# A change to a kernel

A Trainium2 kernel in raw Bass. Each change is traced through the code before it is run; then its result is given, and at the end why.

## The inputs

From the reference program:

~~~python
D_MODEL = 1024
BATCH = 1
SEQ = 128
DEPTH = 1
DEC_BATCH = 1
DEC_SEQ = 1024
PAST_LEN = 256
GRID_W = 64
GLA_HEADS = 4
GLA_DV = (D_MODEL // 2) // GLA_HEADS
GLA_DK = GLA_DV // 2
GLA_GATE_RANK = 16
GLA_GATE_NORM = 16.0
GLA_CHUNK = 64
HEAD_DIM = 64
ATT_HEADS = (D_MODEL // 2) // HEAD_DIM
KV_HEADS = ATT_HEADS // 4
Q_BLOCK = 128
ROPE_THETA = 10000.0
ROPE_AXIS_PAIRS = HEAD_DIM // 4
N_EXPERTS = 32
TOP_K = 4
EXPERT_FF = D_MODEL
SWIGLU_LIMIT = 7.0
SWIGLU_ALPHA = 1.702
RMS_EPS = 1e-6
SPLIT_SIZES = (GLA_HEADS * GLA_DK, GLA_HEADS * GLA_DK, GLA_HEADS * GLA_DV, GLA_HEADS * GLA_DV,
               GLA_GATE_RANK, GLA_GATE_RANK,
               ATT_HEADS * HEAD_DIM, KV_HEADS * HEAD_DIM, KV_HEADS * HEAD_DIM)
D_IN = sum(SPLIT_SIZES)
D_MIX = GLA_HEADS * GLA_DV + ATT_HEADS * HEAD_DIM
kernel_name = "hybrid_gla_gqa_moe_diffusion_step"
~~~

The reference program's inputs, by name, type and shape:

~~~text
x_prompt: float32 [1, 128, 1024]
x_sample: float32 [1, 1024, 1024]
c: float32 [1, 1024]
cache_k: float32 [1, 1, 256, 2, 64]
cache_v: float32 [1, 1, 256, 2, 64]
state_gla_fwd: float32 [1, 1, 4, 64, 128]
state_gla_bwd: float32 [1, 1, 4, 64, 128]
c_ctx: float32 [1024]
w_ada: float32 [1, 1024, 6144]
b_ada: float32 [1, 6144]
norm_mix: float32 [1, 1024]
w_in: float32 [1, 1024, 2336]
w_gate_f: float32 [1, 16, 256]
b_gate_f: float32 [1, 256]
w_gate_b: float32 [1, 16, 256]
b_gate_b: float32 [1, 256]
gla_norm: float32 [1, 128]
q_norm: float32 [1, 64]
k_norm: float32 [1, 64]
w_out: float32 [1, 1024, 1024]
norm_ffn: float32 [1, 1024]
w_router: float32 [1, 1024, 32]
b_router: float32 [1, 32]
w_gu: float32 [1, 32, 1024, 2048]
b_gu: float32 [1, 32, 2048]
w_down: float32 [1, 32, 1024, 1024]
b_down: float32 [1, 32, 1024]
final_norm: float32 [1024]
~~~

## The kernel

This version passes the check below. Parts that the changes do not touch are left out, as marked.

~~~python
import math
import itertools
import concourse.bass as bass
from concourse import mybir
from contextlib import ExitStack, contextmanager
P = 128
class Chain:
    def __init__(self, eng, sem):
        self.eng, self.sem, self.base, self.n = eng, sem, 0, 0
    def start(self, base=0):
        self.base, self.n = base, 0
    def link(self, ins):
# ... lines 13 to 15 left out
def trunk_kernel(nc, t_in, t_out):
    F32, I32, U32 = mybir.dt.float32, mybir.dt.int32, mybir.dt.uint32
# ... lines 18 to 20 left out
    KT = DM // P
    NS = t_in["x_sample"].shape[1] // P
    NT = NS + 1
    TOK = NT * P
# ... lines 25 to 30 left out
    NE = t_in["w_router"].shape[2]
# ... lines 32 to 34 left out
    H = 512
    KEYS = (NS + NC) * P
    C_LR, C_QB, C_KB = 1536, 1568, 2080
    LISTW = TOK
    PADS = P
    UNIT = 64
    CHUNKS = 12
    EARLY = 6
    DELAY = 3
    MAX_UNITS = TOK * TOPK // UNIT + NE
# ... lines 45 to 59 left out
    def spread(row, n=P):
        return row.rearrange("(o n) -> o n", o=1).broadcast_to([n, row.shape[0]])
    ctx = ExitStack()
    with ctx:
# ... lines 64 to 67 left out
        def sem(name):
            if name not in sems:
                sems[name] = nc.alloc_semaphore(name=f"{name}_{stages[0]}")
            return sems[name]
# ... lines 72 to 91 left out
        def ar(at, n, rows=P, r0=0):
            assert at + n <= W
            return AR[r0:r0 + rows, at:at + n]
# ... lines 95 to 117 left out
        nw = ar(51616, 2 * HD)
        gn = ar(51744, DV)
        upper = ar(51872, P)
        ones = ar(52000, P)
        so = [52128]
        def sm(n, rows=P):
            so[0] += n
            assert so[0] <= 52736
            return ar(so[0] - n, n, rows)
        to = [52736]
        def kept(n, rows=P):
            to[0] += n
            return ar(to[0] - n, n, rows)
        ident = kept(P)
        identb = kept(P // 2).bitcast(BF)
        pickrow = kept(4 * UNIT // 2).bitcast(BF)
        RING_A = [r3(ar(4608 + 4096 * i, 4096), KT) for i in range(4)]
        crow = ar(0, P, 2 * KT)
        scT = kept(2 * KT)
        sgc = ar(144, 2 * KT)
        nrow = ar(512, DM)
        bias1 = ar(1536, 4 * H)
        scP1, sel1 = ar(3584, 32 * KT), ar(3840, 2)
        parts1 = [ar(47744 + H * n, H) for n in range(4)]
        braw = ar(40832, 2048, NE)
        bparts = [ar(at, 1024, NE).bitcast(BF) for at in (42880, 43904, 35200)]
        r4 = lambda ap: ap.rearrange("p (d q t) -> p d q t", d=2, q=2)
        kf = r3(ar(22400, NT * H), NT)
        UX = ar(27008, NT * H).rearrange("p (g u c) -> p g u c", g=NT, u=4)
# ... lines 147 to 157 stand in the diff
        seen = ar(50048, H).bitcast(I32)
        scP, sel, keep = ar(50688, 32 * KT), ar(50944, 2), ar(50948, H)
        osq = ar(40320, H)
        oattT = r3(ar(36224, 4 * TOK), 4)
        qst = ar(45184, H)
        pr = [ar(45696 + 2 * KEYS * i, 2 * KEYS) for i in range(2)]
        pT = [ar(at, 2 * KEYS) for at in (22400, 6144)]
        share = ar(24960, H)
        mx3, mx2, c_sum, c_share = ar(25472, 3), ar(25475, 2), ar(25477, NH), ar(25485, NH)
        zeros = ar(25600, P)
        kc = r3(ar(51460, NC * P), NC)
        w_out = r3(ar(27008, KT * DM), KT)
        mE = [[ar(3 * DM * c + DM * i, DM) for i in range(3)] for c in range(2)]
        xr = ar(41472, DM)
        mixs = ar(42496, H)
        x1 = ar(43520, DM)
        h2 = ar(44544, DM)
        mixT = [ar(45568, DM), ar(49984, DM)]
        h2T = ar(46592, DM)
        junkE = ar(47616, H).bitcast(mybir.dt.bfloat16)
        w_rt = r3(ar(48128, KT * NE), KT)
        h2s = ar(6144, DM).bitcast(BF)
        spares = r3(ar(51072, TOPK * NE), TOPK)
        iota, chosen, tokf = ar(51200, UNIT), ar(51264, UNIT), ar(51328, NT)
        padrow, first_row, gate0 = r3(ar(51340, 4), 2), ar(51344, 2), ar(51348, TOPK)
        SLOTS = 2 * CHUNKS
        slot = lambda p, c: 3584 + 2048 * ((5 + CHUNKS * p + c) % SLOTS)
        raw = [[ar(slot(p, c), 2048) for c in range(CHUNKS)] for p in range(2)]
        w_lo = [[ar(slot(p, c), 1024).bitcast(BF) for c in range(CHUNKS)] for p in range(2)]
# ... lines 187 to 219 left out
        listed, held, moved = kept(2).bitcast(I32), kept(2 * DELAY + 2), kept(2 * DELAY)
        present = kept(2).bitcast(I32)
        assert to[0] <= W
        def bank(b, n=H, off=0):
            return PS[:, b * H + off:b * H + off + n]
# ... lines 225 to 227 left out
        def wait(eng, sem_, value):
            eng.wait_ge(sem_, value)
            if not isinstance(value, int):
                eng.wait_ge(sem("ident_in"), 16)
        def settle(eng, steps):
            eng.sem_inc(sem(steps), 1)
        ADA1 = (2, 3, 0, 1)
        W_PIECES = ((C_LR, 32 + H), (C_KB, 2 * P), (0, H), (512, H), (1024, H))
        with stage("pads_out gate_w_in") as block:
# ... lines 237 to 242 left out
            def _(sp):
# ... lines 244 to 249 left out
                sp.dma_start(sel1, t_in["cond_sum"]).then_inc(sem("sel_in"), 16)
# ... lines 251 to 254 left out
                def load(g, slot, src_tile):
                    wait(sp, sem("x_transposed"), g - 1)
                    sp.dma_start(xs[slot], x_lat[ds(src_tile * P, P), :]).then_inc(sem(f"x_in{slot}"), 16)
                    wait(sp, sem("rotated"), g - 1)
                    sp.dma_start(rope[slot], t_in["rope"][ds(src_tile * P, P), :]).then_inc(sem(f"rope_in{slot}"), 16)
# ... lines 260 to 267 left out
                with sp.Fori(0, NS // 2 - 1) as i:
                    load(i * 2 + 2, 0, i * 2 + 1)
                    load(i * 2 + 3, 1, i * 2 + 2)
                load(NS, 0, NS - 1)
# ... lines 272 to 274 left out
            def _(act):
# ... lines 276 to 294 left out
                for i in range(2, 4):
                    for k, mods in enumerate((mAc, mA)):
                        act.wait_ge(sem("mod1_summed"), 2 * i + k + 1)
                        nc.scalar.activation(mods[1][:, ADA1[i] * H:(ADA1[i] + 1) * H], bank(6 + k), ACT.Copy).then_inc(sem("shift_kept"), 1)
                act.dma_start(list_d.rearrange("(p a) w -> p (a w)", p=P), t_in["list_pads"].rearrange("(p a) w -> p (a w)", p=P)).then_inc(sem("pads_out"), 16)
                def body(g, b, n, latent):
# ... lines 301 to 309 left out
                    nc.scalar.activation(lrs, bank(3, 32), ACT.Copy).then_inc(sem("lr_staged"), 1)
                    nc.scalar.activation(va[:, ds(g, 1), :], bank(3, P, 32 + P).unsqueeze(1), ACT.Copy).then_inc(sem("va_kept"), 1)
# ... lines 312 to 314 left out
                    nc.scalar.activation(hT[nb], PS[:, 0:DM], ACT.Copy).then_inc(sem("hT_ready"), 1)
                    wait(act, sem("proj_qk"), g + 1)
                    wait(act, sem("qk_transposed"), g)
                    nc.scalar.activation(qks, bank(4), ACT.Copy).then_inc(sem("qk_staged"), 1)
                    wait(act, sem("qk_transposed"), g + 1)
                    nc.scalar.activation(qkT[:, :, ds(g * P, P)], r3(bank(7), 4), ACT.Copy).then_inc(sem("qkT_kept"), 1)
# ... lines 321 to 324 left out
                    nc.scalar.activation(kaT[:, ds(g * P, P)], bank(7, P), ACT.Copy)
                    nc.scalar.activation(lrT[:, ds(g * P, P)], PS[0:32, 7 * H + P:7 * H + 2 * P], ACT.Copy).then_inc(sem("lrT_kept"), 1)
                act.wait_ge(sem("x_transposed"), 1)
                nc.scalar.activation(hT[0], PS[:, 0:DM], ACT.Copy).then_inc(sem("hT_ready"), 1)
                tiles(act, body)
            @block.gpsimd
            def _(pool):
# ... lines 332 to 334 left out
                nc.gpsimd.memset(ones, 1.0).then_inc(sem("const_set"), 1)
# ... lines 336 to 522 left out
        k_tile = lambda g: qkT[:, 2:4, g * P:(g + 1) * P]
        f_state = lambda g: S0[:, 0:2, :] if g == 1 else UX[:, g - 1, 0:2, :]
        b_state = lambda g: S0[:, 2:4, :] if g == NS else UX[:, g + 1, 2:4, :]
        steps_before = lambda g: max(2 * (g - 1) - 1 if g > 1 else 0, 2 * (NS - g) if g < NS else 0)
        z_bank = lambda i: (0, 1, 4, 5)[i % 4]
        o_bank = lambda s: 4 - 2 * (s % 2)
        u4 = lambda ap: ap.rearrange("p (u t) -> p u t", u=4)
        with stage("pads_out cache_in") as block:
            @block.sync
            def _(sp):
                sp.dma_start(keep, spread(t_in["keep"][0:H])).then_inc(sem("keep_in"), 16)
                for d, name in enumerate(("state_gla_fwd", "state_gla_bwd")):
                    for half in range(2):
                        sp.dma_start(S0[64 * half:64 * half + 64, 2 * d:2 * d + 2, :],
                                     t_in[name][0, 0].rearrange("(q h) k v -> h k q v", h=2)[half]).then_inc(sem("state_in"), 16)
                sp.dma_start(sel, t_in["cond_sum"]).then_inc(sem("sel_in"), 16)
                sp.dma_start(seen, t_in["seen"]).then_inc(sem("seen_in"), 16)
                def load(n):
                    if n >= 2:
                        sp.wait_ge(sem("ada_parted"), n - 1)
                    sp.dma_start(RING_B[n % 2], w_ada_v[:, :, (n + 4) * H:(n + 5) * H]).then_inc(sem(f"ada2_in{n % 2}"), 16)
                def rows(n):
                    if n >= 2:
                        sp.wait_ge(sem("mod2_ready"), n - 1)
                    sp.dma_start(brow2[n % 2], spread(t_in["b_ada"][0, (n + 4) * H:(n + 5) * H], 1)).then_inc(sem(f"brow2_in{n % 2}"), 16)
                    if n in (4, 5):
                        if n == 5:
                            sp.wait_ge(sem("mod2_ready"), 5)
                        sp.dma_start(nrow2, spread(t_in["norm_ffn"][0, (n - 4) * H:(n - 3) * H], 2)).then_inc(sem("nrow2_in"), 16)
# ... lines 552 to 561 stand in the diff
                    rows(n)
                    if n == 3:
                        sp.wait_ge(sem("added"), 1)
                        for d, name in enumerate(("new_sf", "new_sb")):
                            for half in range(2):
                                sp.dma_start(t_out[name][0, 0].rearrange("(q h) k v -> h k q v", h=2)[half],
                                             UX[64 * half:64 * half + 64, 0, 2 * d:2 * d + 2, :]).then_inc(sem("out_states"), 16)
                sp.wait_ge(sem("z_made"), NT)
                for a in range(NC):
                    sp.dma_start(kc[:, a, :], t_in["cache_k"][0, 0, a * P:(a + 1) * P].rearrange("s h d -> s (h d)")).then_inc(sem("cache_in"), 16)
                    sp.dma_start(va[:, NT + a, :], t_in["cache_v"][0, 0, a * P:(a + 1) * P].rearrange("s h d -> s (h d)")).then_inc(sem("cache_in"), 16)
                row_out(NADA - 2)
                row_out(NADA - 1)
                sp.wait_ge(sem("rows_out0"), 16 * NADA // 2)
                sp.wait_ge(sem("rows_out1"), 16 * NADA // 2)
                sp.wait_ge(sem("out_states"), 64)
                clear_past(sp)
            @block.scalar
            def _(act):
                own = Chain(act, sem("own_gla_act"))
                def size(i):
                    act.wait_ge(sem("z_made"), i + 1)
                    own.link(nc.scalar.activation(u4(ag[i]), u4(bank(z_bank(i))), ACT.Abs))
                    nc.scalar.activation(ag[i], ag[i], ACT.Exp, scale=-1.0).then_inc(sem("z_exp"), 1)
                def log(i):
                    act.wait_ge(sem("z_exp"), i + 1)
                    nc.scalar.activation(ag[i], ag[i], ACT.Ln, bias=1.0).then_inc(sem("ln_made"), 1)
                def grow(i):
                    g = FIRST[i]
                    act.wait_ge(sem("decay_made"), i + 1)
                    if i >= 2:
                        act.wait_ge(sem("kf_made"), i - 1)
                    nc.scalar.activation(ek[i % 2], Dt[i % 2], ACT.Exp, scale=-1.0 / 16).then_inc(sem("ek_made"), 1)
                    act.wait_ge(sem("qf_made"), i)
                    nc.scalar.activation(eq, Dt[i % 2], ACT.Exp, scale=1.0 / 16).then_inc(sem("eq_made"), 1)
                    nc.scalar.activation(vecs[:, :, :, g], vecs[:, :, :, g], ACT.Exp, scale=1.0 / 16).then_inc(sem("vecs_made"), 1)
                def keep_turned(i):
                    act.wait_ge(sem("kf_turned"), i + 1)
                    act.wait_ge(sem("sums_made"), i)
# ... lines 601 to 608 stand in the diff
                    act.wait_ge(sem("ada_summed"), n + 1)
                    if n >= 2:
                        act.wait_ge(sem(f"rows_out{n % 2}"), 16 * (n // 2))
                    nc.scalar.activation(mrow2[n % 2], bank(7)[0:2, :], ACT.Copy).then_inc(sem("mod2_ready"), 1)
                def square(s):
                    act.wait_ge(sem("gla_made"), s + 1)
                    act.wait_ge(sem("o_mean"), s)
                    for h in range(GH):
                        last = nc.scalar.activation(osq[:, h * P:(h + 1) * P], bank(o_bank(s) + h % 2, P, h // 2 * P), ACT.Square, accum_out=so4[:, h:h + 1])
                    last.then_inc(sem("o_squared"), 1)
                for i in range(3):
                    size(i)
                for i in range(3):
                    log(i)
                for i in range(NT):
                    grow(i)
                    if i + 3 < NT and i % 3 == 0:
                        size(i + 3)
                        size(i + 4)
                    if i + 4 < NT and i % 3 == 1:
                        size(i + 4)
                        for k in range(i + 2, i + 5):
                            log(k)
                    if i < NADA:
                        ada_keep(i)
                    keep_turned(i)
                    if i < NADA:
                        ada_row(i)
                for s in range(NT):
                    square(s)
# ... lines 639 to 644 stand in the diff
                nc.gpsimd.memset(sc_both[1], 0.0).then_inc(sem("sc_cleared"), 1)
                pool.wait_ge(sem("state_in"), 64)
                def decayed(i):
                    g = FIRST[i]
                    pool.wait_ge(sem("eq_made"), i + 1)
                    pool.wait_ge(sem("kf_made"), i + 1)
                    nc.gpsimd.tensor_tensor(k_tile(g), q_tile(g), r4(eq)[:, 1], ALU.mult).then_inc(sem("qf_b_made"), 1)
                    pool.wait_ge(sem("qf_b_made"), i + 1)
                    nc.gpsimd.tensor_tensor(q_tile(g), q_tile(g), r4(eq)[:, 0], ALU.mult).then_inc(sem("qf_made"), 1)
                def centred(s):
                    g = SECOND[s]
                    pool.wait_ge(sem("vecs_made"), FIRST.index(g) + 1)
                    pool.wait_ge(sem("stepped"), steps_before(g))
                    if s >= 3:
                        pool.wait_ge(sem("gla_made"), s - 1)
                    for d, state in enumerate((f_state(g), b_state(g))):
                        nc.gpsimd.tensor_tensor(Sc[s % 2][:, 2 * d:2 * d + 2, :], state, vecs[:, 2, 2 * d:2 * d + 2, g:g + 1].broadcast_to([P, 2, P]),
                                                ALU.mult).then_inc(sem("centred"), 1)
                for i in range(NT):
                    decayed(i)
                for s in range(NT):
                    if s == 0:
                        centred(1)
                    elif s + 1 < NT:
                        centred(s + 1)
                    pool.wait_ge(sem("o_mean"), s + 1)
                    nc.gpsimd.tensor_tensor(ro4, vo4, negh[:, 0:4], ALU.pow).then_inc(sem("o_rstd"), 1)
            @block.vector
            def _(dve):
# ... lines 674 to 677 left out
                def decay(i):
                    g = FIRST[i]
                    l, l4, p4 = ag[i], u4(ag[i]), u4(pre)
# ... lines 681 to 683 left out
                    own.link(nc.vector.tensor_tensor_scan(pre, keep, l, 0.0, ALU.mult, ALU.add))
# ... lines 685 to 715 left out
                def ada_scaled(n):
                    dve.wait_ge(sem("ada_summed"), n + 1)
# ... lines 718 to 720 left out
                def mask(s):
# ... lines 722 to 724 left out
                    nc.vector.tensor_copy(spare[:, 0:1], ones[:, 0:1])
# ... lines 726 to 765 left out
            def _(pe):
# ... lines 767 to 773 left out
                                                start=True, stop=True)
                    last.then_inc(sem("z_made"), 1)
                def turn(i):
                    g = FIRST[i]
                    pe.wait_ge(sem("kf_made"), i + 1)
                    pe.wait_ge(sem("kTM_made"), i)
                    for u in range(4):
                        last = nc.tensor.transpose(bank(2, P, u * P), kf[:, g, u * P:(u + 1) * P], ident)
                    last.then_inc(sem("kf_turned"), 1)
                def sums(i):
                    g = FIRST[i]
                    pe.wait_ge(sem("kTM_made"), i + 1)
                    pe.wait_ge(sem("added"), i)
                    for u in range(4):
                        for half in range(2):
                            h = 2 * (u % 2) + half
                            last = nc.tensor.matmul(bank(3, P, u * P)[64 * half:64 * half + 64], kTM[:, u * P + 64 * half:u * P + 64 * half + 64],
                                                    v_all[:, g, h * DV:(h + 1) * DV], start=True, stop=True)
                    last.then_inc(sem("sums_made"), 1)
                def ada_part(n):
                    pe.wait_ge(sem(f"ada2_in{n % 2}"), 16 * (n // 2 + 1))
                    pe.wait_ge(sem("part_kept"), n)
                    for jj in range(2):
                        for r in range(4):
                            j = 2 * r + jj
                            last = nc.tensor.matmul(bank(6)[32 * r:32 * r + 32], scP[:, j * 32:(j + 1) * 32], RING_B[n % 2][:, j, :],
                                                    start=(jj == 0), stop=(jj == 1))
                    last.then_inc(sem("ada_parted"), 1)
                def ada_sum(n):
# ... lines 803 to 810 stand in the diff
                    pe.wait_ge(sem("gla_masked"), 2 * s)
                    for u in range(4):
                        for half in range(2):
                            rows = slice(64 * half, 64 * half + 64)
                            last = nc.tensor.matmul(bank(half, P, u * P), kf[rows, g, u * P:(u + 1) * P], qkT[rows, u, g * P:(g + 1) * P],
                                                    start=True, stop=True)
                    last.then_inc(sem("gla_scored"), 1)
                def mix(s):
                    g = SECOND[s]
                    pe.wait_ge(sem("gla_done"), max(s - 1, 0))
                    if s:
                        pe.wait_ge(sem("centred"), 2 * s)
                    pe.wait_ge(sem("gla_masked"), 2 * s + 2)
                    for q in range(2):
                        out = lambda half: bank(o_bank(s) + half, P, q * P)
                        if s:
                            for u in (q, 2 + q):
                                for half in range(2):
                                    rows = slice(64 * half, 64 * half + 64)
                                    nc.tensor.matmul(out(half), qkT[rows, u, g * P:(g + 1) * P], Sc[s % 2][rows, u, :], start=(u == q), stop=False)
                        for half in range(2):
                            h = 2 * q + half
                            for u in (q, 2 + q):
                                last = nc.tensor.matmul(out(half), sc[s % 2][half][:, u * P:(u + 1) * P], v_all[:, g, h * DV:(h + 1) * DV],
                                                        start=(s == 0 and u == q), stop=(u == 2 + q))
                    last.then_inc(sem("gla_made"), 1)
                for i in range(5):
                    gates(i)
                pe.wait_ge(sem("scP_made"), 1)
# ... lines 840 to 877 left out
        with stage("pads_out mE_in w_out_in", clear_own=True) as block:
# ... lines 879 to 932 left out
            def _(act):
# ... lines 934 to 942 left out
                nc.scalar.activation(kaT[:, TOK:TOK + NC * P], bank(O_BANK, NC * P), ACT.Copy).then_inc(sem("kcT_kept"), 1)
# ... lines 944 to 946 left out
                nc.scalar.activation(pT[1][:, 0:NH * P], PS[:, T_BANKS[0] * H:(T_BANKS[0] + 2) * H], ACT.Copy).then_inc(sem("c_pT"), 1)
                exps(0, 0)
                act.wait_ge(sem("shares_spread"), 1)
                nc.scalar.activation(share, bank(T_BANKS[0]), ACT.Copy).then_inc(sem("share_kept"), 1)
                def cycle(t, r):
                    n = t * RG + r
                    m, p = n - 1, (r - 1) % 2
                    if turns_on(t, r):
                        for i in range(4 if r == 0 else 3):
                            wait(act, sem("p_turned"), m * 5 + i + 1)
                            nc.scalar.activation(turned_to(p, i), bank(t_bank(r - 1, i)), ACT.Copy).then_inc(sem(f"pT_kept{i}"), 1)
                    def keep_shares():
                        wait(act, sem("shares_spread"), t + 1)
                        wait(act, sem("norm_done"), t)
                        nc.scalar.activation(share, bank(T_BANKS[0]), ACT.Copy).then_inc(sem("share_kept"), 1)
# ... lines 962 to 1139 left out
        def final(e):
            return isinstance(e, int) and e == NE - 1
# ... lines 1142 to 1150 left out
        def expert_units_dividing(eng, body):
# ... lines 1152 to 1155 left out
            def expert(e, p):
                s = 0 if isinstance(e, int) and e == 0 else bound(eng, e)
                if final(e):
# ... lines 1159 to 1169 left out
        def chunks_to_divide(e, p, first, last):
            if first:
                yield e, p, 10
                yield e, p, 11
                if not final(e):
# ... lines 1175 to 1181 left out
        B_GATE, B_UP, B_Y, B_ACT, B_X, T_GATE, T_UP, T_Y = range(8)
# ... lines 1183 to 1187 left out
        with stage("") as block:
            @block.sync
            def _(sp):
                def load(e, p, c):
                    sp.dma_start(raw_chunk(p, c), chunk_src(e, c)).then_inc(sem(arrived(p, c)), 16)
                def tile(g, x_src):
# ... lines 1194 to 1201 left out
                    if isinstance(g, int) and g == LATE:
                        sp.wait_ge(sem("projected"), NT)
                        load(0, 0, EARLY)
                        load(0, 0, EARLY + 1)
# ... lines 1206 to 1211 left out
                for c in range(EARLY + 2, CHUNKS):
                    load(0, 0, c)
                load(1, 1, 0)
                load(1, 1, 1)
                sp.wait_ge(sem("x1_out"), 16 * NT)
                load(1, 1, 2)
                sp.wait_ge(sem("h2_transposed"), NT)
                load(1, 1, 3)
                sp.wait_ge(sem("routed"), NT)
                load(1, 1, 4)
                load(1, 1, 5)
# ... lines 1223 to 1225 left out
                load(1, 1, 6)
                sp.wait_ge(sem("h2_out"), 16 * NT)
                for c in range(7, CHUNKS - 2):
                    load(1, 1, c)
# ... lines 1230 to 1232 left out
                load(1, 1, CHUNKS - 2)
                load(1, 1, CHUNKS - 1)
                def reload(e, p):
                    past, present = bound(sp, e - 1), bound(sp, e)
                    for c in range(CHUNKS - 2):
                        wait(sp, sem(f"used{c + 2}"), past)
                        load(e, p, c)
                    for c in range(CHUNKS - 2, CHUNKS):
                        wait(sp, sem(f"used{c - 10}"), present)
                        load(e, p, c)
# ... lines 1243 to 1261 left out
            def _(pool):
# ... lines 1263 to 1281 left out
                nc.gpsimd.tensor_copy(slots, padid.broadcast_to([P, DELAY + 1])).then_inc(sem("held_made"), 1)
                pool.sem_inc(sem("x_turned"), 1)
# ... lines 1284 to 1302 left out
                nc.gpsimd.memset(yo, 0.0).then_inc(sem("y_made"), DELAY)
# ... lines 1304 to 1307 left out
                def shift(j, fresh):
                    wait(pool, sem("added_up"), j * 16)
                    settle(pool, "pool_steps")
                    nc.gpsimd.tensor_copy(moved, held[:, 0:2 * DELAY]).then_inc(sem("moved_made"), 1)
# ... lines 1312 to 1315 left out
                    else:
                        pool.sem_inc(sem("taken"), 1)
                    nc.gpsimd.tensor_copy(held[:, 2:2 * DELAY + 2], moved).then_inc(sem("taken"), 1)
                def add_up(j):
                    wait(pool, sem("taken"), j * 2 + 2)
                    wait(pool, sem("y_made"), j + 1)
                    settle(pool, "pool_steps")
                    pool.indirect_dma_start(out=moe_halves,
                                            out_offset=bass.IndirectOffsetOnAxis(ap=held.bitcast(U32)[:, 2 * DELAY:2 * DELAY + 1], axis=0),
                                            in_=yo, in_offset=None, compute_op=ALU.add).then_inc(sem("added_up"), 16)
                def fetch(e, at):
                    row = nc.s_assert_within(e * LISTW + at * UNIT, 0, (NE - 1) * LISTW + TOK - UNIT,
                                             skip_runtime_bounds_check_because="an expert has at most TOK rows, in TOK / 64 units")
                    pairs = list_d[ds(row, UNIT), :].rearrange("t (h w) -> t h w", h=2)
# ... lines 1330 to 1344 left out
                def units(e):
# ... lines 1346 to 1349 left out
                    body(last, None if final(e) else (e + 1, 0))
# ... lines 1351 to 1355 left out
                T = pool.value_load(tstart[0:1, NE:NE + 1], min_val=0, max_val=MAX_UNITS)
                wait(pool, sem("gathered"), T * 16)
                gather(T)
                for i in range(DELAY):
                    shift(T + i, False)
                    add_up(T + i)
                wait(pool, sem("added_up"), T * 16 + 16 * DELAY)
                wait(pool, sem("gathered"), T * 16 + 16)
                pool.sem_inc(sem("all_added"), 1)
# ... lines 1365 to 1368 left out
            def _(act):
                def turned_mix(g, b):
# ... lines 1371 to 1373 left out
                    nc.scalar.activation(mixT[b][:, 0:H], bank(2), ACT.Copy).then_inc(sem("mixT_made"), 1)
# ... lines 1375 to 1377 left out
                def h2_hi(g):
                    wait(act, sem("h2_made"), g + 1)
                    wait(act, sem("h2_out"), g * 16)
                    nc.scalar.activation(h2s.rearrange("p (h q c) -> p h q c", h=2, q=2)[:, :, 0, :],
                                         h2.rearrange("p (h c) -> p h c", h=2), ACT.Copy).then_inc(sem("h2_hi_made"), 1)
                def turned_h2(b):
                    wait(act, sem("h2_transposed"), b + 1)
                    wait(act, sem("routed"), b)
                    nc.scalar.activation(h2T, PS[:, 4 * H:6 * H], ACT.Copy).then_inc(sem("h2T_made"), 1)
# ... lines 1387 to 1389 left out
                def bias_gu(e):
                    act.dma_start(rows_gu[0:12, :], bias_d[ds(e, 1), 0:4].rearrange("o x r c -> (o x r) c")).then_inc(sem("b_gu_in"), 16)
                def bias_dn(e):
                    act.dma_start(rows_dn[0:6, :], bias_d[ds(e, 1), 4:6].rearrange("o x r c -> (o x r) c")).then_inc(sem("b_dn_in"), 16)
                def hi(e, p, c):
# ... lines 1395 to 1399 left out
                    nc.scalar.activation(high(e, p, c), raw[p][c], ACT.Copy).then_inc(sem(f"hi_made{c}"), 1)
# ... lines 1401 to 1404 left out
                def body(g, b=None):
# ... lines 1406 to 1409 left out
                    if g == 1:
                        act.wait_ge(sem("rows_cleared"), 2)
                        bias_gu(0)
                        bias_dn(0)
                    if g == LATE - 1:
                        act.wait_ge(sem("mix_staged"), 5)
                        hi(0, 0, 0)
                    if g == LATE:
                        hi(0, 0, 1)
                    square(g)
                    gates_exp(g - 1)
                    if g == LATE:
                        hi(0, 0, 2)
                    h2_hi(g)
                for g in range(1, NT):
                    body(g)
                turned_h2(LATE)
                hi(0, 0, 3)
                gates_exp(LATE)
                hi(0, 0, 4)
                def keep_x(j):
                    act.wait_ge(sem("x_turned"), j + 2)
                    if not opening(j):
                        wait(act, sem("used7"), j)
                    nc.scalar.activation(xT, bank(B_X).bitcast(BF), ACT.Copy).then_inc(sem("xT_made"), 1)
                def act_hi(j):
                    wait(act, sem("act_turned"), j + 1)
                    nc.scalar.activation(aT_hi, bank(B_ACT), ACT.Copy).then_inc(sem("ahi_made"), 1)
                def sigmoid(j):
                    wait(act, sem("used3"), j + 1)
# ... lines 1440 to 1449 stand in the diff
                    nc.scalar.activation(bank(B_GATE), bank(T_GATE), ACT.Copy).then_inc(sem("gate_laid"), 1)
                def result(j):
                    act.wait_ge(sem("used11"), j + 1)
                    wait(act, sem("taken"), j * 2 + 2 * (DELAY + 1))
                    nc.scalar.activation(yo, bank(B_Y), ACT.Copy, scale=held[:, 2 * DELAY + 1:2 * DELAY + 2]).then_inc(sem("y_made"), 1)
                hi(0, 0, 5)
                keep_x(0)
                for c in range(6, 10):
                    hi(0, 0, c)
                act.wait_ge(sem("tiles_known"), 2)
                def body(e, p, j, first, n):
                    last = n is not None
                    chunks = chunks_to_divide(e, p, first, last)
# ... lines 1463 to 1475 stand in the diff
                        act.wait_ge(sem("used7"), 1)
                        nc.scalar.activation(xT, bank(B_X).bitcast(BF), ACT.Copy).then_inc(sem("xT_made"), 1)
# ... lines 1478 to 1496 stand in the diff
                    act.wait_ge(sem("final_summed"), g + 1)
                    nc.scalar.activation(x1s[g], ys[g], ACT.Square, accum_out=ssG[:, g:g + 1]).then_inc(sem("final_squared"), 1)
            @block.vector
            def _(dve):
                own = Chain(dve, sem("own_e"))
                NORM_LINKS, PICK_LINKS, ENTER_LINKS = 1, 7, 5
                def front(g):
                    gate = mE[1 if isinstance(g, int) and g == 0 else 0][0]
                    wait(dve, sem("projected"), g + 1)
                    wait(dve, sem("x1_out"), g * 16)
                    nc.vector.tensor_tensor(x1, PS[:, 0:DM], gate, ALU.mult).then_inc(sem("mix_gated"), 1)
                    wait(dve, sem("mix_gated"), g + 1)
                    wait(dve, sem("xr_in"), g * 16 + 16)
                    nc.vector.tensor_tensor(x1, x1, xr, ALU.add).then_inc(sem("x1_made"), 1)
                def norm(g):
                    _, scale, shift = mE[1 if isinstance(g, int) and g == 0 else 0]
                    wait(dve, sem("x1_squared"), g + 1)
                    nc.vector.tensor_scalar(msq, ss, 1.0 / DM, EPS, ALU.mult, ALU.add).then_inc(sem("x1_mean"), 1)
                    wait(dve, sem("x1_rstd"), g + 1)
                    wait(dve, sem("h2_transposed"), g)
                    own.link(nc.vector.scalar_tensor_tensor(h2, x1, rstd, scale, ALU.mult, ALU.mult))
                    nc.vector.tensor_tensor(h2, h2, shift, ALU.add).then_inc(sem("h2_made"), 1)
                    wait(dve, sem("h2_hi_made"), g + 1)
                    parts_of = h2s.rearrange("p (h q c) -> p h q c", h=2, q=2)
                    nc.vector.tensor_tensor(parts_of[:, :, 1, :], h2.rearrange("p (h c) -> p h c", h=2), parts_of[:, :, 0, :],
                                            ALU.subtract).then_inc(sem("h2_split"), 1)
                def pick(b):
                    wait(dve, sem("routed"), b + 1)
                    own.link(nc.vector.tensor_tensor(logit, bank(6, NE), brt, ALU.add))
# ... lines 1526 to 1602 left out
                own.link(nc.vector.tensor_tensor_scan(tstartf, ones[:, 0:NE], ntl, 0.0, ALU.mult, ALU.add))
# ... lines 1604 to 1610 left out
                def swish(j):
                    wait(dve, sem("sig_made"), j + 1)
                    nc.vector.tensor_tensor(gsig, bank(B_GATE), uact, ALU.mult).then_inc(sem("g_made"), 1)
                def up(j):
                    own.start(j * LINKS)
                    wait(dve, sem("used7"), j + 1)
                    wait(dve, sem("g_made"), j + 1)
                    own.link(nc.vector.tensor_scalar(uact, bank(B_UP), 8.0, -6.0, ALU.min, ALU.max))
                    nc.vector.scalar_tensor_tensor(uact, gsig, SWISH_TOP, uact, ALU.min, ALU.mult).then_inc(sem("act_made"), 1)
# ... lines 1620 to 1623 left out
                def body(e, p, j, first, n):
                    last = n is not None
                    chunks = chunks_to_divide(e, p, first, last)
# ... lines 1627 to 1640 left out
                T = dve.value_load(tstart[0:1, NE:NE + 1], min_val=0, max_val=MAX_UNITS)
                act_lo(T - 1)
# ... lines 1643 to 1663 left out
            def _(pe):
# ... lines 1665 to 1694 left out
                def rank(b):
# ... lines 1696 to 1698 left out
                    nc.tensor.matmul(bank(7, NE), ones, pickedsum, start=False, stop=True).then_inc(sem("placed"), 1)
# ... lines 1700 to 1740 left out
                nc.tensor.matmul(bank(6, NE), ones, pickedsum, start=True, stop=True).then_inc(sem("counted"), 1)
# ... lines 1742 to 1747 left out
                def turn_act(j):
                    wait(pe, sem("act_made"), j + 1)
                    for k in range(4):
                        last = nc.tensor.transpose(bank(B_ACT, P, k * P), uact[:, k * P:(k + 1) * P], ident)
                    last.then_inc(sem("act_turned"), 1)
                def bias(b, rows, first):
                    for g in range(2):
                        ins = nc.tensor.matmul(bank(b)[group(g)], pickrow[:, (first + g) * UNIT:(first + g + 1) * UNIT], rows,
                                               start=True, stop=True)
                    return ins
                def product(b, parts, p, c, e1):
                    wait(pe, sem(f"lo_made{c}"), e1)
                    wh, wl = r3(high(e1 - 1, p, c), 2), r3(w_lo[p][c], 2)
                    for kk in range(2):
                        k = c % 4 * 2 + kk
                        cols = slice((k % 4) * P + (k // 4) * 64, (k % 4) * P + (k // 4) * 64 + 64)
                        for part, w in ((0, wh), (0, wl), (1, wh)):
                            for g in range(2):
                                last = nc.tensor.matmul(bank(b)[group(g)], parts[part][:, cols], w[:, kk, g * H:(g + 1) * H],
                                                        start=False, stop=(k == KT - 1 and part == 1), skip_group_check=True)
                    last.then_inc(sem(f"used{c}"), 1)
                x_parts = (xT[:, 0:H], xT[:, H:2 * H])
                a_parts = (aT_hi, aT_lo)
                def down(j, p, e1, entering=None):
                    wait(pe, sem("y_laid"), j + 1)
                    if entering is not None:
                        wait(pe, sem("b_dn_in"), entering * 16 + 16)
                        bias(T_Y, rows_dn, 0)
                    wait(pe, sem("alo_made"), j + 1)
                    for c in range(8, 12):
                        product(B_Y, a_parts, p, c, e1)
                pe.wait_ge(sem("mix_gated"), NT)
                turn_x(0)
# ... lines 1781 to 1787 stand in the diff
                        bias(T_GATE, rows_gu, 0)
                    wait(pe, sem("xT_made"), j + 1)
                    for c in range(4):
                        product(B_GATE, x_parts, p, c, e + 1)
# ... lines 1792 to 1798 stand in the diff
                    for c in range(4, 8):
                        product(B_UP, x_parts, p, c, e + 1)
                    if opening(j):
                        turn_x(j + 1)
                        pe.wait_ge(sem("b_dn_in"), 16)
                        bias(B_Y, rows_dn, 0)
                        bias(T_Y, rows_dn, 0).then_inc(sem("y_bias_made"), 1)
                    else:
                        down(j - 1, 1 - p if first else p, e if first else e + 1, e if first else None)
                expert_units(pe, body)
                T = pe.value_load(tstart[0:1, NE:NE + 1], min_val=0, max_val=MAX_UNITS)
                turn_act(T - 1)
                down(T - 1, 1, NE)
        with nc.Block() as block:
            @block.sync
            def _(sp):
                clear_past(sp)
        for s_ in past:
            nc.release_semaphore(s_)
def constants(NS, NT, NE, LISTW, HD, grid_w=64, theta=10000.0):
    import numpy as np
    out = {"ident": np.eye(P, dtype=np.float32)}
    col, row = np.arange(P)[None, :], np.arange(P)[:, None]
    out["upper"] = (col > row).astype(np.float32)
    see = np.stack([np.stack([row <= col] * 2, 1), np.stack([row >= col] * 2, 1)], 1)
    out["seen"] = see.astype(np.int32).reshape(P, 4 * P)
# ... lines 1825 to 1831 stand in the diff
    out["bias_rows"] = np.where(rows, 0x3F803F80, 0).astype(np.int32)
    pads = np.zeros((NE * LISTW, 4), np.int32)
    pads[:, 0] = 2 * (NT * P + np.arange(NE * LISTW) % 64)
    pads[:, 2] = pads[:, 0] + 1
    out["list_pads"] = pads
    t = np.arange(NS * P)
    inv = (1.0 / (theta ** (np.arange(HD // 4, dtype=np.float32) / np.float32(HD // 4)))).astype(np.float32)
    ang = np.concatenate([(t // grid_w)[:, None].astype(np.float32) * inv, (t % grid_w)[:, None].astype(np.float32) * inv], 1)
    cos, sin = np.cos(ang).astype(np.float32), np.sin(ang).astype(np.float32)
    out["rope"] = np.concatenate([np.repeat(cos, 2, 1), np.stack([-sin, sin], 2).reshape(NS * P, HD)], 1).astype(np.float32)
    return {k: np.ascontiguousarray(v) for k, v in out.items()}
_INS = ["x_prompt", "x_sample", "c", "cache_k", "cache_v", "state_gla_fwd", "state_gla_bwd", "c_ctx", "w_ada", "b_ada",
        "norm_mix", "w_in", "w_gate_f", "b_gate_f", "w_gate_b", "b_gate_b", "gla_norm", "q_norm", "k_norm", "w_out",
        "norm_ffn", "w_router", "b_router", "w_gu", "b_gu", "w_down", "b_down", "final_norm"]
_OUTS = [("y_prompt", (1, 128, 1024)), ("y_sample", (1, 1024, 1024)), ("new_k", (1, 1, 128, 2, 64)),
         ("new_v", (1, 1, 128, 2, 64)), ("new_sf", (1, 1, 4, 64, 128)), ("new_sb", (1, 1, 4, 64, 128))]
def kernel(**inputs):
    import numpy as np
    import concourse.bacc as bacc
    from concourse.bass_utils import run_bass_kernel_spmd
    nc = bacc.Bacc("TRN2", target_bir_lowering=False, num_devices=1)
    arrays = {n: np.ascontiguousarray(inputs[n]) for n in _INS}
    arrays.update(constants(8, 9, 32, 1152, 64))
    t_in, t_out, given = {}, {}, {}
    for n, a in arrays.items():
        given[f"in_{n}"] = a
        t_in[n] = nc.dram_tensor(f"in_{n}", a.shape, mybir.dt.from_np(a.dtype), kind="ExternalInput").ap()
    for n, shape in _OUTS:
        t_out[n] = nc.dram_tensor(f"out_{n}", shape, mybir.dt.float32, kind="ExternalOutput").ap()
# ... lines 1861 to 1863 left out
~~~

## The check

Each version is built for the chip and then run in the instruction-level simulator with its race detector on. The run must end, and the outputs must be finite and agree with the reference within bounds. A version can fail by a data race, a semaphore race, a deadlock, NaN or inf, wrong values, a read of memory that it has not written, or a refusal by the build. The simulator fills memory that was never written with NaN and refuses most reads of bytes that still belong to an earlier tile.

## Change 1, to the kernel above

~~~diff
--- before.py
+++ after.py
@@ -147,11 +147,13 @@
         ag = [ar(27008 + H * g, H) for g in (0, 1, 8, 2, 7, 3, 6, 4, 5)]
         S0 = r3(ar(31616, H), 4)
         RING_B = [r3(ar(32128 + 4096 * i, 4096), KT) for i in range(2)]
-        pre, eq, kTM, part = (ar(40320 + H * i, H) for i in range(4))
+        pre, eq, kTM = (ar(40320 + H * i, H) for i in range(3))
         Dt, ek = ([ar(42368 + H * (2 * k + i), H) for i in range(2)] for k in range(2))
         nrow2 = ar(44416, H, 2)
         mrow2 = [ar(44928 + H * i, H, 2) for i in range(2)]
-        brow2 = [ar(45952 + H * i, H, 1) for i in range(2)]
+        BIAS_ROW = 98
+        part2 = [ar(45952 + H * i, H) for i in range(2)]
+        brow2 = [ar(45952 + H * i, H, 1, BIAS_ROW) for i in range(2)]
         sc = [[ar(46976 + 2 * H * i + H * half, H) for half in range(2)] for i in range(2)]
         sc_both = [ar(46976 + 2 * H * i, 2 * H) for i in range(2)]
         Sc = [r3(ar(49024 + H * i, H), 4) for i in range(2)]
@@ -552,10 +554,11 @@
                 def row_out(n):
                     sp.wait_ge(sem("mod2_ready"), n + 1)
                     sp.dma_start(mod_d[:, 2 + n // 2, (n % 2) * H:(n % 2 + 1) * H], mrow2[n % 2]).then_inc(sem(f"rows_out{n % 2}"), 16)
+                load(0)
+                load(1)
+                sp.wait_ge(sem("part2_cleared"), 1)
                 rows(0)
                 rows(1)
-                load(0)
-                load(1)
                 for n in range(2, NADA):
                     load(n)
                     row_out(n - 2)
@@ -601,8 +604,11 @@
                     nc.scalar.activation(kTM, bank(2), ACT.Copy).then_inc(sem("kTM_made"), 1)
                 def ada_keep(n):
                     act.wait_ge(sem("ada_parted"), n + 1)
-                    act.wait_ge(sem("ada_summed"), n)
-                    nc.scalar.activation(part, bank(6), ACT.Copy).then_inc(sem("part_kept"), 1)
+                    if n >= 2:
+                        act.wait_ge(sem("ada_summed"), n - 1)
+                    else:
+                        act.wait_ge(sem("part2_cleared"), 1)
+                    nc.scalar.activation(part2[n % 2][0:BIAS_ROW], bank(6)[0:BIAS_ROW], ACT.Copy).then_inc(sem("part_kept"), 1)
                 def ada_row(n):
                     if n in (4, 5):
                         return
@@ -639,6 +645,7 @@
             @block.gpsimd
             def _(pool):
                 nc.gpsimd.memset(scP, 0.0).then_inc(sem("scP_cleared"), 1)
+                nc.gpsimd.memset(ar(45952, 2 * H), 0.0).then_inc(sem("part2_cleared"), 1)
                 pool.wait_ge(sem("scP_cleared"), 1)
                 nc.gpsimd.tensor_copy(scP.rearrange("p (j m) -> p j m", j=KT)[:, :, 0:2], scT.rearrange("p (c j) -> p j c", c=2)).then_inc(sem("scP_made"), 1)
                 nc.gpsimd.memset(sc_both[0], 0.0).then_inc(sem("sc_cleared"), 1)
@@ -803,8 +810,7 @@
                     pe.wait_ge(sem("part_kept"), n + 1)
                     pe.wait_ge(sem(f"brow2_in{n % 2}"), 16 * (n // 2 + 1))
                     pe.wait_ge(sem("mod2_ready"), n)
-                    nc.tensor.matmul(bank(7)[0:2, :], ones[0:1, 0:2], brow2[n % 2], start=True, stop=False)
-                    nc.tensor.matmul(bank(7)[0:2, :], sel, part, start=False, stop=True).then_inc(sem("ada_summed"), 1)
+                    nc.tensor.matmul(bank(7)[0:2, :], sel, part2[n % 2], start=True, stop=True).then_inc(sem("ada_summed"), 1)
                 def score(s):
                     g = SECOND[s]
                     pe.wait_ge(sem("qf_made"), FIRST.index(g) + 1)
@@ -1440,10 +1446,11 @@
                     if not opening(j):
                         wait(act, sem("act_turned"), j)
                     nc.scalar.activation(uact, bank(B_GATE), ACT.Sigmoid, scale=1.702).then_inc(sem("sig_made"), 1)
-                def lay_y_up(j):
-                    act.wait_ge(sem("y_made"), j + (DELAY - 1))
+                def lay_y(j):
+                    wait(act, sem("y_made"), j + (DELAY - 1))
+                    nc.scalar.activation(bank(B_Y), bank(T_Y), ACT.Copy).then_inc(sem("y_laid"), 1)
+                def lay_up(j):
                     wait(act, sem("act_made"), j)
-                    nc.scalar.activation(bank(B_Y), bank(T_Y), ACT.Copy).then_inc(sem("y_laid"), 1)
                     nc.scalar.activation(bank(B_UP), bank(T_UP), ACT.Copy).then_inc(sem("up_laid"), 1)
                 def lay_gate(j):
                     wait(act, sem("g_made"), j)
@@ -1463,13 +1470,20 @@
                     def divide(count):
                         for at in itertools.islice(chunks, count):
                             hi(*at)
+                    if not first:
+                        lay_up(j)
                     if not opening(j):
-                        lay_y_up(j)
+                        lay_y(j)
                     if last:
                         divide(2 if first else 1)
                     if not opening(j):
                         act_hi(j - 1)
                     sigmoid(j)
+                    if last:
+                        act.sem_inc(sem("gate_laid"), 1)
+                    if first and not final(e):
+                        wait(act, sem("used4"), j + 1)
+                        bias_gu(e + 1)
                     divide(2)
                     if opening(j):
                         act.wait_ge(sem("x_turned"), 3)
@@ -1478,19 +1492,20 @@
                     else:
                         keep_x(j + 1)
                     divide(2 if first else 1)
-                    lay_gate(j + 1)
+                    if not last:
+                        lay_gate(j + 1)
                     if opening(j):
                         act.wait_ge(sem("y_bias_made"), 1)
                     else:
                         result(j - 1)
+                    if last:
+                        act.sem_inc(sem("up_laid"), 1)
                     if first and not final(e):
-                        wait(act, sem("used4"), j + 1)
-                        bias_gu(e + 1)
                         bias_dn(e + 1)
                     divide(None)
                 expert_units_dividing(act, body)
                 T = act.value_load(tstart[0:1, NE:NE + 1], min_val=0, max_val=MAX_UNITS)
-                lay_y_up(T)
+                lay_y(T)
                 act_hi(T - 1)
                 result(T - 1)
                 for g in range(NT):
@@ -1781,7 +1796,8 @@
                 pe.wait_ge(sem("tiles_known"), 2)
                 def body(e, p, j, first):
                     if not opening(j):
-                        wait(pe, sem("gate_laid"), j)
+                        pe.wait_ge(sem("gate_laid"), j)
+                        wait(pe, sem("g_made"), j)
                     if first:
                         wait(pe, sem("b_gu_in"), e * 16 + 16)
                         bias(B_GATE, rows_gu, 0)
@@ -1792,7 +1808,8 @@
                     if not opening(j):
                         turn_act(j - 1)
                         turn_x(j + 1)
-                        wait(pe, sem("up_laid"), j)
+                        pe.wait_ge(sem("up_laid"), j)
+                        wait(pe, sem("act_made"), j)
                     if first:
                         bias(B_UP, rows_gu, 2)
                         bias(T_UP, rows_gu, 2)
@@ -1825,7 +1842,7 @@
     out["keep"] = (np.arange(NT * P) % P != 0).astype(np.float32)
     token = row + P * np.arange(NT)[None, :]
     halves = np.stack([2 * token, 2 * token + 1], 2).reshape(P, 2 * NT)
-    out["cond_sum"] = (row % 32 == np.arange(2)[None, :]).astype(np.float32)
+    out["cond_sum"] = ((row % 32 == np.arange(2)[None, :]) | (row == 98)).astype(np.float32)
     out["tokid"] = np.concatenate([halves, 2 * NT * P + row], 1).astype(np.float32)
     out["expert_id"] = np.arange(NE, dtype=np.float32)
     rows = np.repeat((row // 3 == np.arange(4)[None, :]), 32, 1)
~~~

### Trace

1. The diff, in order.
 - Layout: `part` (41856..42368) goes. `part2` is two full-height buffers at 45952 and 46464, and `brow2` becomes partition 98 of the same columns.
 - SP: the ada2 loads come first, then a wait on `part2_cleared`, then `rows(0)` and `rows(1)`.
 - ACT `ada_keep`: writes partitions 0..97 of `part2[n % 2]`; for n>=2 it waits `ada_summed` n-1.
 - Pool: a memset of 45952..46976 that increments `part2_cleared`.
 - PE `ada_sum`: one matmul into bank 7 in place of two.
 - ACT expert stage: `lay_y_up` is split into `lay_y` and `lay_up`; last units use `sem_inc` on `gate_laid` and `up_laid`; `bias_gu` moves forward.
 - PE: direct waits on `g_made` and `act_made`.
 - `cond_sum`: row 98 is 1 in both columns.

2. Space and neighbours. `mrow2` ends at 44928+1024 = 45952, `part2` ends at 46976, and `sc` starts there. `pr` (45696) and `mixT` (45568) belong to other stages. The new range was already held by `brow2`, but on partition 0 only. Does anything live there on the other partitions during this stage? No printed buffer of the stage does. Lines 95 to 117 are left out, so that much stays unseen.

3. Contents of the 128-row operand of `matmul(bank(7)[0:2, :], sel, part2[n % 2], start=True, stop=True)`. Rows 0..97 come from bank 6, row 98 from the bias DMA, rows 99..127 from the memset. `sel` is 1 where row%32 is 0 or 1, so rows 0,1,32,33,64,65,96,97 are all copied. Row 98 adds the bias to both outputs, as the removed ones-matmul did. Rows 99..127 have weight 0 and value 0, so no NaN enters. The ACT read starts at partition 0 with 98 partitions, and a DMA to one partition is a plain row. A start=True matmul overwrites both output rows.

4. Order on the two buffers.
 - n=0,1: `rows` and `ada_keep` both wait `part2_cleared` 1; the Pool memset has no earlier wait in front of it. PE waits `part_kept` and `brow2_in`, both behind the clear.
 - n=2: `ada_keep(2)` waits `ada_summed` 1, so sum(0), the last reader of buffer 0, is complete. `rows(2)` waits `mod2_ready` 1, which follows the same sum.
 - n=7: `ada_summed` 6 covers sum(5), the previous user of buffer 1.
 DMA writes partition 98 while ACT writes 0..97, which is disjoint. Bank 6 is still guarded by `part_kept` n in `ada_part`. This place closes.

5. Does row 98 of `cond_sum` harm stage one, where `sel1` loads the same array? Row 98 of a part is output column 2 of the r=3 group (96+2). Only columns 0 and 1 of each 32-column block carry the condition in stage two's `scP`, whose others are memset to 0. `scP1` has the same 32*KT shape. Its fill is left out, but if it is zeroed alike, the part's row 98 is 0 and the sum is unchanged.

6. Counts of `gate_laid`. Each body adds one: `lay_gate(j + 1)` if not last, else the `sem_inc` after `sigmoid(j)`. PE body j waits j. With units 0,1 of an expert and unit 2 opening the next: body 0 gives 1 by copy, body 1 gives 2 by `sem_inc`, and PE body 2 waits 2. Can the `sem_inc` of body 1 meet PE's wait for 1 in place of the copy's increment? ACT reaches it only past `used3` >= 2, which PE raises after its own wait for `gate_laid` 1. It cannot.

7. A `sem_inc` is no completion signal (the Trainium skill's PSUM page says this of sequencer instructions), so is B_GATE free when PE writes the new bias? PE now also does `wait(pe, sem("g_made"), j)`. The swish(j-1) behind that waited `sig_made`, so both readers of B_GATE are complete. The last reader of T_GATE is an earlier `lay_gate`, whose increment PE has consumed. No bank conflict remains.

8. Counts of `up_laid`. A non-first body j adds one in `lay_up(j)`; a last body adds one at its end for unit j+1. Units 0,1|2|3: lay_up(1) gives 1, the end of body 1 gives 2, the end of body 2 gives 3; PE waits 1, 2, 3. The end of body 1 comes after `keep_x(2)`, which waits `used7` 2, and PE raises that after its wait for `up_laid` 1. A single-unit opening expert passes through the explicit `used7` 1 wait instead. B_UP's reader up(j-1) is covered by PE's `act_made` j. `lay_up(j)` waits `act_made` j, itself behind `used7` j, which follows the T_UP bias on PE.

9. `lay_y(j)` lost its `act_made` wait. It writes B_Y and reads T_Y. `y_made` >= j+2 is DELAY 3 plus j-1 results, so result(j-2) has finished reading B_Y. That result waited `used11` j-1, and PE made any T_Y bias of body j-1 before those products. For j=1 the ACT queue has already waited `y_bias_made`. In a first body, does sigmoid now overwrite `uact` too early? It waits `act_turned` j, which lies behind `act_made` j and the transpose that read `uact`. Closed.

10. The earlier `bias_gu(e + 1)` waits `used4` j+1. Could that hang? PE needs `b_gu_in` for e, `xT_made` j+1 from body j-1, `up_laid` j, `act_made` j, turn_x(j+1), and `lo_made4` for e. ACT has issued its part in earlier bodies or before this point; chunks 10 and 11 are not needed by `used4`. Sigmoid's `act_turned` j already brings PE to turn_act(j-1). The DVE order (1627 to 1640) is left out, but up(j-1) belongs to its body j-1, since only `act_lo(T - 1)` follows the loop. In the opening, PE reaches c=4 before turn_x(1). No cycle shows. All four readers of `rows_gu` precede `used4`.

11. `bias_dn(e + 1)` remains after `result(j - 1)`, whose `used11` j follows the T_Y bias reading `rows_dn`; the opening has `y_bias_made`. Register waits keep their form: `pe.wait_ge(..., j)` is followed by a `wait` that adds the constant one. At the end `lay_y(T)` feeds down(T-1) through `y_laid` T, and nobody printed needs another `up_laid`.

12. Weighing. The riskiest new access is PE's bias write into B_GATE after a bare `sem_inc`; `wait(pe, sem("g_made"), j)` closes it. Next comes the shared row 98 of `cond_sum`, which rests on a zeroed `scP1`. What is left is the unseen layout of lines 95 to 117 and the unseen meaning of `last` in the unit generator, which must come just before each new expert, as the chunk division also requires. The forecast is a pass.

Verdict before the run: it passes the check (chance of passing: 83 in 100).

### Result

The version passed the check. It also gave the right result on a Trainium2 chip.

## Why change 1 passed

A near version failed with a semaphore race:

~~~text
SemaphoreRace: Activation (I-5015) increments semaphore 222:gate_laid_3 from 3 to 4 and is not ordered after PE (I-7740)'s wait for it >= 3, which can be met by Activation (I-4996) (incremented it to 3) and also by this update: on hardware the wait may pass after either.
~~~

From that version to this one:

~~~diff
--- before.py
+++ after.py
@@ -1473,7 +1473,4 @@
                     if not first:
                         lay_up(j)
-                    if last:
-                        act.sem_inc(sem("up_laid"), 1)
-                        act.sem_inc(sem("gate_laid"), 1)
                     if not opening(j):
                         lay_y(j)
@@ -1483,4 +1480,6 @@
                         act_hi(j - 1)
                     sigmoid(j)
+                    if last:
+                        act.sem_inc(sem("gate_laid"), 1)
                     if first and not final(e):
                         wait(act, sem("used4"), j + 1)
@@ -1500,4 +1499,6 @@
                     else:
                         result(j - 1)
+                    if last:
+                        act.sem_inc(sem("up_laid"), 1)
                     if first and not final(e):
                         bias_dn(e + 1)
~~~

The easiest place to break is a last unit, where ACT raises `gate_laid` and `up_laid` by bare `sem_inc` instead of by a copy. Semaphores here only count, so an increment to j+1 must come after PE has passed its wait for j, or after the increments which that wait counts. `sigmoid(j)` waits `used3` at j+1, which PE's products raise after `pe.wait_ge(sem("gate_laid"), j)`, and `act.sem_inc(sem("gate_laid"), 1)` now stands behind it. The `up_laid` increment stands behind `keep_x(j + 1)`, which waits `used7` at j+1 (in the opening body, the explicit `used7` 1), and that is raised after PE's `up_laid` wait.

The near version had both `sem_inc` lines before `lay_y(j)` and `sigmoid(j)`. The waits ahead of them, such as `act_made` j, prove only PE's previous body. The message fits: Activation I-5015 takes `gate_laid` from 3 to 4, unordered after PE I-7740's wait for 3, which I-4996 or this update can meet. This is likely the increment at the start of body 3. The rule is that an update must be ordered after a wait that it can also meet, or after the increments which that wait counts.

The bare increments signal no completion, as the Trainium skill's PSUM page says of sequencer instructions. PE's own waits on `g_made` j and `act_made` j guard the banks.

The trace in hindsight. The forecast was right. Step 6 decided it: it asked whether the bare increment can meet PE's earlier wait and closed that with `used3` >= 2 for body 1, which is j+1. Step 8 did the same for `up_laid` with `used7` 2; its totals 1, 2, 3 recount correctly. Step 7 closed the bank hazard with `g_made`. Steps 2 and 5 rested on left-out layout and on the unseen fill of `scP1`, step 10 on the unseen DVE order, and step 12 on the unseen unit generator. The pass settles these for the simulated run, and the chip run gave the right result as well.

To carry over. When a counted increment is detached from its copy and issued as a bare `sem_inc`, check that the issuing engine first waits on something the waiter raises after passing its previous wait on that semaphore, or on the completion of the increments which that wait counts. Check too that the waiter separately waits for the readers of the bank it is about to write.
